# A change to a kernel

A Trainium2 kernel in raw Bass. Each change is traced through the code before it is run; then its result is given, and at the end why.

## The inputs

From the reference program:

~~~python
D_MODEL = 2048
BATCH = 1
SEQ = 256
DEPTH = 1
MEM_LEN = 256
MLA_HEADS = 8
MLA_NOPE_DIM = 128
MLA_ROPE_DIM = 64
MLA_QK_DIM = MLA_NOPE_DIM + MLA_ROPE_DIM
MLA_V_DIM = 128
MLA_Q_RANK = 512
MLA_KV_RANK = 256
SB_HEADS = 8
SB_HEAD_DIM = 128
MLA_OUT = MLA_HEADS * MLA_V_DIM
SB_OUT = SB_HEADS * SB_HEAD_DIM
D_MIX = MLA_OUT + SB_OUT
IN_SPLITS = (MLA_Q_RANK,
             MLA_Q_RANK + MLA_KV_RANK,
             MLA_Q_RANK + MLA_KV_RANK + MLA_ROPE_DIM,
             MLA_Q_RANK + MLA_KV_RANK + MLA_ROPE_DIM + SB_OUT,
             MLA_Q_RANK + MLA_KV_RANK + MLA_ROPE_DIM + 2 * SB_OUT)
IN_COLS = MLA_Q_RANK + MLA_KV_RANK + MLA_ROPE_DIM + 3 * SB_OUT
MEM_HEADS = 4
MEM_HEAD_DIM = 128
N_GROUPS = 4
EXPERTS_PER_GROUP = 8
N_EXPERTS = N_GROUPS * EXPERTS_PER_GROUP
TOP_K = 2
D_EXPERT = 512
Q_BLOCK = 128
ROPE_THETA = 10000.0
EPS = 1e-6
kernel_name = "hymba_mla_stickbreaking_hiermoe_block"
~~~

The reference program's inputs, by name, type and shape:

~~~text
x: float32 [1, 256, 2048]
mem: float32 [1, 256, 2048]
positions: int32 [1, 256]
norm_mix: float32 [1, 2048]
w_in: float32 [1, 2048, 3904]
norm_q_lat: float32 [1, 512]
w_q_b: float32 [1, 512, 1536]
norm_kv_lat: float32 [1, 256]
w_kv_b: float32 [1, 256, 2048]
norm_mla_out: float32 [1, 1024]
norm_sb_out: float32 [1, 1024]
w_out: float32 [1, 2048, 2048]
norm_mem_x: float32 [1, 2048]
norm_mem_src: float32 [1, 2048]
w_mem_q: float32 [1, 2048, 512]
w_mem_kv: float32 [1, 2048, 1024]
w_mem_o: float32 [1, 512, 2048]
norm_ffn: float32 [1, 2048]
w_group: float32 [1, 2048, 4]
b_group: float32 [1, 4]
w_expert_router: float32 [1, 2048, 32]
b_expert: float32 [1, 32]
w_gate: float32 [1, 32, 2048, 512]
w_up: float32 [1, 32, 2048, 512]
w_down: float32 [1, 32, 512, 2048]
norm_final: float32 [2048]
~~~

## The kernel

This version passes the check below. Parts that the changes do not touch are left out, as marked.

~~~python
from contextlib import ExitStack
import concourse.bass as bass
from concourse import mybir
F32 = mybir.dt.float32
F32R = mybir.dt.float32r
I32 = mybir.dt.int32
U32 = mybir.dt.uint32
ALU = mybir.AluOpType
ACT = mybir.ActivationFunctionType
AX = mybir.AxisListType.X
P = 128
SEQ, D = 256, 2048
TT = SEQ // P
KD = D // P
# ... lines 15 to 30 left out
RING = 4
BY_GAIN = 3
LAST_BANKS = [[0, 1, 2, 3], [5, 6, 4, 7]]
X_PARTS = 4
# ... lines 35 to 37 left out
UK = 2
UN = 512
Q_LAT, KV_LAT, SB_Q, SB_K, SB_V, Q_PE, Q_NOPE, K_NOPE, V_MLA = 0, 1, 2, 4, 6, 8, 9, 11, 13
# ... lines 41 to 52 left out
for _c in range(CHUNKS):
    if _c == W_OUT:
        UNITS += [(_c + g, i) for i0, i1 in ((0, 3), (3, 4)) for g in range(2) for i in range(i0, i1)]
    elif _c != W_OUT + 1:
        UNITS += [(_c, i) for i in range(chunk_tiles(_c) // UK)]
POS = {unit: n for n, unit in enumerate(UNITS)}
START = [POS[(c, 0)] for c in range(CHUNKS)]
DONE = [POS[(c, chunk_tiles(c) // UK - 1)] + 1 for c in range(CHUNKS)]
EARLY_AT = [START[W_OUT + 2] + 4 + 2 * n for n in range(12)] + [START[MEM_Q] + 5 + n for n in range(4)]
LATENT = [(c, i) for c in range(Q_PE, MEM_K) for i in range(chunk_tiles(c) // UK)]
MEM_UNITS = [(c, i) for c in (MEM_K, MEM_V) for i in range(KD // UK)]
# ... lines 64 to 67 left out
SPLITS = [("mix", KD), ("q", 4), ("kv", 2), ("mem", KD), ("out", KD), ("memx", KD)]
# ... lines 69 to 74 left out
SPLIT_BANK = []
for _name, _k in SPLITS:
    for _i in range(_k // 2):
        _b = len(SPLIT_BANK)
        SPLIT_BANK.append({"mem": 6 + _b % 2, "out": (7, 7, 7, 7, 7, 7, 4, 5)[_i % 8]}.get(_name, 4 + _b % 4))
def bank_before(b):
    return max([a for a in range(b) if SPLIT_BANK[a] == SPLIT_BANK[b]], default=None)
def layer(nc, x, mem, positions, norm_mix, w_in, norm_q_lat, w_q_b, norm_kv_lat, w_kv_b,
# ... lines 83 to 87 left out
    def S(name):
        if name not in sems:
            sems[name] = ctx.enter_context(nc.semaphore(name))
        return sems[name]
    with ctx:
# ... lines 93 to 104 left out
        x_res = place("x_res", [P, TT, D])
        a_hi_at = at[0]
        a_hi = place("a_hi", [P, KD, SEQ], F32R)
        a_lo_at = at[0]
        a_lo = place("a_lo", [P, KD, SEQ], F32R)
        w_at = at[0]
        w_raw = place("w_raw", [P, RING, UK, UN])
        w_hi = place("w_hi", [P, RING, UK, UN], F32R)
        w_lo = place("w_lo", [P, RING, UK, UN], F32R)
# ... lines 114 to 117 left out
        ident = place("ident", [P, P])
# ... lines 119 to 125 left out
        before = sb_mask[:, 0:P]
        g_nat_at = at[0]
        g_nat = place("g_nat", [86, P])
        g_t = place("g_t", [P, 86])
# ... lines 130 to 155 left out
        o_cat = place("o_cat", [P, TT, D])
        c_q = place("c_q", [P, TT, Q_RANK])
        c_kv = place("c_kv", [P, TT, KV_RANK + ROPE])
        mem_junk = place("mem_junk", [P, D], offset=km_at)
        mem_sb = place("mem_sb", [P, TT, D], offset=o_at)
# ... lines 161 to 166 left out
        down0 = place("down0", [P, 2, D], offset=e_at + 4 * 16 * 1024)
        down1 = place("down1", [P, 2, D], offset=a_lo_at)
# ... lines 169 to 195 left out
        both = place("both", [P, 36], offset=a_hi_at + 15 * 1024)
# ... lines 197 to 200 left out
        comb_0 = place("comb_0", [P, TT, SLOTS], offset=g_nat_at)
        hot = place("hot", [P, TT, SLOTS], offset=g_nat_at + 256)
        hot_f = place("hot_f", [P, 2, TT, SLOTS], offset=above_at)
        turned_6 = place("turned_6", [P, TT + 1, P], offset=mla_mask_at)
        comb = place("comb", [P, TT, NJ, SLOTS], offset=end_at + 6144)
        sg = place("sg", [P, P], offset=end_at + 6144 + 1024)
        act = place("act", [P, P], offset=end_at + 6144 + 1536)
        g_fin = place("g_fin", [P, D], offset=e_at)
        squares = place("squares", [P, UN], offset=w_at)
        squares_v = place("squares_v", [P, UN], offset=w_at + 2048)
        x_gain = place("x_gain", [P, BY_GAIN, UN], offset=w_at + 4096)
        comb_t, act_t = turned_6[:, 0:TT, :], turned_6[:, TT, :]
        x_sum = place("x_sum", [P, TT, D], offset=a_hi_at)
        down_first = place("down_first", [P, 2, D], offset=a_hi_at)
        ps = [ctx.enter_context(nc.psum_tensor(f"ps{i}", [P, 512], F32)) for i in range(8)]
        def unit_src(c, i):
            rows = slice(i * UK * P, (i + 1) * UK * P)
            def cols(w, n0, n=UN):
                return w[0, rows, n0:n0 + n].rearrange("(k p) n -> p k n", p=P)
            def headed(w, width, h0, nh, lo, hi):
                return w[0, rows, h0 * width:(h0 + nh) * width].rearrange(
                    "(k p) (h c) -> p k h c", p=P, c=width)[:, :, :, lo:hi]
            if MEM_K <= c <= MEM_V:
                return [cols(w_mem_kv, (c - MEM_K) * UN)]
            if c < Q_PE:
                n0 = {Q_LAT: 0, KV_LAT: Q_RANK}.get(c, Q_RANK + KV_RANK + ROPE + (c - SB_Q) * UN)
                return [cols(w_in, n0, chunk_cols(c))]
            if c == Q_PE:
                return [headed(w_q_b, HD + ROPE, 0, HEADS, HD, HD + ROPE)]
# ... lines 230 to 235 left out
            if c < MEM_Q:
                q, g = divmod(c - W_OUT, 2)
                rows = slice((g * HEADS + i * UK) * P, (g * HEADS + (i + 1) * UK) * P)
                return [w_out[0, rows, q * UN:(q + 1) * UN].rearrange("(k p) n -> p k n", p=P)]
            if c == MEM_Q:
                return [cols(w_mem_q, 0)]
            return [cols(w_mem_o, (c - MEM_O) * UN)]
# ... lines 243 to 281 left out
        def _(sp):
# ... lines 283 to 293 left out
            def early_piece(n):
                if n == 0:
                    sp.wait_ge(S("split_turned"), SPLIT0["memx"] // 2)
                    sp.wait_ge(S("head_squared"), 4 * HEADS)
                if n < 8:
                    m, k = n // 4, 2 * (n % 4)
                    w = (w_gate, w_up)[m][0, 0].rearrange("(k p) f -> p k f", p=P)
                    k0 = KD // 2 + k
                    sp.dma_start(gu[0][:, 1, m, k:k + 2, :], w[:, k0:k0 + 2, :]).then_inc(
                        S("gu_loaded01"), 16)
                else:
                    j, side = divmod(n - 8, 2)
                    if j == 2 and side == 0:
                        sp.wait_ge(S("w_used"), START[MEM_Q])
                    cols = slice(side * D // 2, (side + 1) * D // 2)
# ... lines 309 to 316 stand in the diff
                if u == RING:
                    load_small()
                if u >= RING:
# ... lines 320 to 325 stand in the diff
                                     src[:, k]).then_inc(S(f"w_loaded{u % RING}"), 16)
                else:
                    sp.dma_start(dst, src).then_inc(S(f"w_loaded{u % RING}"), 16)
                if u in EARLY_AT:
                    early_piece(EARLY_AT.index(u))
            def load_gate_up(e, side, used=None, halves=(0, 1), sides=(0, 1)):
                wg = w_gate[0, e].rearrange("(p k) f -> p (k f)", k=KD)
                wu = w_up[0, e].rearrange("(p k) f -> p (k f)", k=KD)
                half = KD // 2 * FE
                for b in halves:
                    if used is not None:
                        sp.wait_ge(S(f"gu_used{b}"), used)
# ... lines 338 to 353 left out
            sp.wait_ge(S("w_used"), START[MEM_O])
# ... lines 355 to 364 left out
            sp.wait_ge(S("w_split"), len(UNITS))
            load_gate_up(1, 1, halves=(0,), sides=(0,))
            sp.wait_ge(S("w_used"), len(UNITS) - 2)
            load_quarter(0, 1, 1)
            load_quarter(1, 0, 1)
            sp.wait_ge(S("w_used"), len(UNITS))
# ... lines 371 to 422 left out
            for half in range(2):
                cols = slice(half * D // 2, (half + 1) * D // 2)
                for jj in range(2):
                    for b, dst in enumerate((down0, down1)):
# ... lines 427 to 429 left out
                        sp.dma_start(dst[:, jj, cols],
                                     w_down[0, EXPERTS - 1, j * P:(j + 1) * P, cols]).then_inc(
                                         S(f"last_down{half}{jj}"), 16)
            sp.wait_ge(S("gu_used1"), total_1)
            sp.dma_start(g_fin[:, :], norm_final.rearrange("(a d) -> a d", a=1).to_broadcast([P, D])
                         ).then_inc(S("final_gain_loaded"), 16)
            for g, (made, need) in ((0, ("final_scaled", 1)), (2, ("final", 1)),
                                    (1, ("final_scaled", 2)), (3, ("final", 2))):
                sp.wait_ge(S(made), need)
                cols = slice(g * UN, (g + 1) * UN)
                sp.dma_start(out[0, 0:P, cols], x_sum[:, 0, cols]).then_inc(S("stored"), 16)
            for half, (scaled, direct) in enumerate(((BY_GAIN, 3), (BY_GAIN, 5))):
                sp.wait_ge(S("final_scaled"), scaled)
                sp.wait_ge(S("final"), direct)
                cols = slice(half * D // 2, (half + 1) * D // 2)
                sp.dma_start(out[0, P:2 * P, cols], x_sum[:, 1, cols]).then_inc(S("stored"), 16)
            sp.wait_ge(S("stored"), 16 * 6)
        @block.tensor
        def _(pe):
            def split_turn(name, src, k_from=0, k_to=None):
                k0, kn = SPLIT0[name], SPLIT_K[name]
                for kk in range(k_from // 2, (kn if k_to is None else k_to) // 2):
# ... lines 452 to 458 stand in the diff
                            k = 2 * kk + i
                            mm = pe.transpose(ps[SPLIT_BANK[b]][:, i * SEQ + t * P:i * SEQ + (t + 1) * P],
                                              src[:, t, k * P:(k + 1) * P], ident[:, :])
                    mm.then_inc(S("split_turned"), 1)
            def out_turn(n):
                p, b = OUT_PAIRS[n], SPLIT0["out"] // 2 + n
                pe.wait_ge(S("o_copied"), 2 * (p % 4) + 2)
                if n < 6:
                    pe.wait_ge(S("split_lo"), 2 * bank_before(b) + 2)
                for i in range(2):
                    for t in range(TT):
                        k = 2 * p + i
                        mm = pe.transpose(ps[SPLIT_BANK[b]][:, i * SEQ + t * P:i * SEQ + (t + 1) * P],
                                          o_cat[:, t, k * P:(k + 1) * P], ident[:, :])
                mm.then_inc(S("split_turned"), 1)
            def project_units(c, units, a0=0, hi=a_hi, lo=a_lo):
                kn, n = chunk_tiles(c), chunk_cols(c)
                acc = [ps[acc_bank(c) + t] for t in range(TT)]
                for i in units:
                    if i == 0 and c >= 2:
                        pe.wait_ge(*chunk_out(bank_user(c)))
                    u = POS[(c, i)]
                    pe.wait_ge(S("w_rounded"), u + 1)
                    pe.wait_ge(S("w_split"), u + 1)
                    for j in range(UK):
                        k = i * UK + j
                        for t in range(TT):
                            xh = hi[:, a0 + k, t * P:(t + 1) * P]
                            xl = lo[:, a0 + k, t * P:(t + 1) * P]
                            wh, wl = w_hi[:, u % RING, j, 0:n], w_lo[:, u % RING, j, 0:n]
                            pe.matmul(acc[t][:, 0:n], xh, wh, start=(k == 0), stop=False)
                            pe.matmul(acc[t][:, 0:n], xh, wl, start=False, stop=False)
                            mm = pe.matmul(acc[t][:, 0:n], xl, wh, start=False, stop=(k == kn - 1))
                    mm.then_inc(S("w_used"), 1)
            def keep_running(bank, n):
                for _ in range(n):
                    pe.matmul(ps[bank][:, 0:P], ident[:, :], ident[:, :], start=True, stop=True)
            def project(c, a0=0, hi=a_hi, lo=a_lo):
                project_units(c, range(chunk_tiles(c) // UK), a0, hi, lo)
            def turn(c):
# ... lines 499 to 503 left out
                for b in range(1 if c == KV_LAT else 2):
                    m = bank0[c] + b
                    bank = ps[turn_bank(m)]
                    if m >= 4:
                        pe.wait_ge(S("turn_copied"), turn_free(m))
                    for i in range(1 if c == KV_LAT else 2):
                        for t in range(TT):
                            f = 2 * b + i
                            mm = pe.transpose(bank[:, i * SEQ + t * P:i * SEQ + (t + 1) * P],
                                              nat[:, j % 2, t, f * P:(f + 1) * P], ident[:, :])
                    mm.then_inc(S("turned"), 1)
            pe.wait_ge(S("ident_made"), 1)
# ... lines 516 to 528 stand in the diff
                    pe.wait_ge(S("gains_loaded"), 7 * 16)
                    pe.transpose(ps[3][:, 0:86], g_nat[:, :], ident[0:86, 0:86]).then_inc(
                        S("gains_turned"), 1)
            pe.wait_ge(S("consts"), 1)
            for c in range(KV_LAT, Q_PE):
                if c == KV_LAT:
                    pe.wait_ge(S("gains_copied"), 2)
                project(c)
                if c == SB_K + 1:
                    pe.wait_ge(S("turn_copied"), bank0[SB_K])
                    split_turn("kv", c_kv)
                if c == SB_K + 1:
                    pe.wait_ge(S("split_lo"), SPLIT0["q"] + 4)
                if c == SB_V:
                    pe.wait_ge(S("split_lo"), SPLIT0["kv"] + 2)
                if SB_Q <= c - 1 < SB_V:
                    turn(c - 1)
                if c == SB_K:
                    pe.wait_ge(S("turn_copied"), bank0[SB_Q + 1])
                    split_turn("q", c_q)
# ... lines 549 to 551 left out
            for n, (c, i) in enumerate(LATENT):
                if c < K_NOPE:
                    project_units(c, [i], 0, cq_hi, cq_lo)
                else:
                    project_units(c, [i], 0, ckv_hi, ckv_lo)
                if n < KD // 2:
                    split_turn("mem", mem_sb, 2 * n, 2 * n + 2)
# ... lines 559 to 562 left out
            def scores(h):
# ... lines 564 to 573 left out
                for t in range(TT):
                    n = (t + 1) * P
                    o = s[:, 0:P] if t == 0 else s[:, P:BLK]
                    q = slice(t * P, (t + 1) * P)
# ... lines 578 to 581 left out
            def project_out(c, i):
                n = OUT_PAIRS.index(4 * (c - W_OUT) + i)
                pe.wait_ge(S("split_lo"), SPLIT0["out"] + 2 * n + 2)
                project_units(c, [i], HEADS * (c - W_OUT))
            def turn_probs(h):
# ... lines 587 to 589 left out
                for i in range(3):
                    mm = pe.transpose(ps[4][:, i * P:(i + 1) * P], p_mla[:, h % 2, i * P:(i + 1) * P],
                                      ident[:, :])
# ... lines 593 to 602 left out
            def values(h):
# ... lines 604 to 606 left out
                d = slice(h * HD, (h + 1) * HD)
# ... lines 608 to 617 left out
            pe.wait_ge(S("split_lo"), SPLIT0["mem"] + 2)
            project_units(MEM_K, [0])
            pe.wait_ge(S("turn_copied"), bank0[MEM_K])
            scores(0)
            pe.wait_ge(S("split_lo"), SPLIT0["mem"] + KD)
            project_units(MEM_K, [1])
            for h in range(HEADS):
                later(h)
                turn_probs(h)
                if h < HEADS - 1:
                    c, j = MEM_UNITS[2 * h + 2]
                    project_units(c, [j])
# ... lines 630 to 633 left out
                    project_units(c, [j])
# ... lines 635 to 653 left out
            for q in range(1, D // UN):
# ... lines 655 to 657 left out
                split_turn("memx", x_res, 4 * (q - 1), 4 * q)
                project(W_OUT + 2 * q + 1, a0=HEADS)
            pe.wait_ge(S("split_lo"), SPLIT0["memx"] + KD - 4)
            project_units(MEM_Q, range(0, 3), 0, a2_hi, a2_lo)
            pe.wait_ge(*chunk_out(MEM_Q - 1))
            split_turn("memx", x_res, KD - 4, KD)
            project_units(MEM_Q, [3], 0, a2_hi, a2_lo)
            def project_tile(c, i, t, hi, lo):
# ... lines 666 to 668 left out
                pe.wait_ge(S("w_rounded"), u + 1)
                pe.wait_ge(S("w_split"), u + 1)
                for j in range(UK):
                    k = i * UK + j
                    xh, xl = hi[:, k, t * P:(t + 1) * P], lo[:, k, t * P:(t + 1) * P]
                    wh, wl = w_hi[:, u % RING, j, :], w_lo[:, u % RING, j, :]
                    pe.matmul(acc[:, :], xh, wh, start=(k == 0), stop=False)
                    pe.matmul(acc[:, :], xh, wl, start=False, stop=False)
                    mm = pe.matmul(acc[:, :], xl, wh, start=False, stop=(k == kn - 1))
                if t == TT - 1:
                    mm.then_inc(S("w_used"), 1)
                return mm
            def turn_queries(t):
                pe.wait_ge(S(f"queries_copied{t}"), 1)
                for f in range(MEM_HEADS):
                    mm = pe.transpose(ps[5 + t][:, f * P:(f + 1) * P],
                                      nat[:, 1, t, f * P:(f + 1) * P], ident[:, :])
# ... lines 686 to 694 left out
            def mem_turn(t, p):
# ... lines 696 to 699 left out
                for i in range(2):
                    for m in range(2):
                        mm = pe.transpose(ps[4 + 3 * p][:, (2 * i + m) * P:(2 * i + m + 1) * P],
                                          pm[:, p, i, m * P:(m + 1) * P], ident[:, :])
# ... lines 704 to 712 left out
            def memo_turn(t):
                pe.wait_ge(S("mem_o_copied"), t + 1)
                for h in range(MEM_HEADS):
                    mm = pe.transpose(ps[5 + t][:, h * P:(h + 1) * P],
                                      o_mem[:, t, h * HD:(h + 1) * HD], ident[:, :])
# ... lines 718 to 720 left out
            pe.wait_ge(S("split_lo"), SPLIT0["memx"] + KD)
# ... lines 722 to 742 left out
            project_tile(MEM_O, 0, 0, a_hi, memo_lo)
            memo_turn(1)
            project_tile(MEM_O, 1, 0, a_hi, memo_lo).then_inc(S("tile_made"), 1)
            project_tile(MEM_O + 1, 0, 0, a_hi, memo_lo)
            project_tile(MEM_O + 1, 1, 0, a_hi, memo_lo).then_inc(S("tile_made"), 1)
            pe.wait_ge(S("memo_lo"), 2)
            for q in range(2):
                for i in range(2):
                    project_tile(MEM_O + q, i, 1, a_hi, memo_lo)
            def router_turn(q):
                pe.wait_ge(*chunk_out(MEM_O + q))
                for b in range(2):
                    if q >= 1:
                        pe.wait_ge(S("h_copied"), 4 * q - 2 + 2 * b)
                    for i in range(2):
                        for t in range(TT):
                            k = 4 * q + 2 * b + i
                            mm = pe.transpose(ps[4 + b][:, i * SEQ + t * P:i * SEQ + (t + 1) * P],
                                              x_res[:, t, k * P:(k + 1) * P], ident[:, :])
                    mm.then_inc(S("h_turned"), 1)
            def last_turn(t):
                pe.wait_ge(S("h_copied"), 12)
                pe.wait_ge(*((S("tile_added"), 1) if t == 0 else chunk_out(CHUNKS - 1)))
                for i in range(4):
                    k = KD - 4 + i
                    mm = pe.transpose(ps[4 + t][:, i * P:(i + 1) * P], x_res[:, t, k * P:(k + 1) * P],
                                      ident[:, :])
# ... lines 770 to 781 left out
            project_units(MEM_O + 2, [0], lo=memo_lo)
            router_turn(1)
            project_units(MEM_O + 2, [1], lo=memo_lo)
# ... lines 785 to 787 left out
            project_tile(MEM_O + 3, 0, 0, a_hi, memo_lo)
            router_turn(2)
            project_tile(MEM_O + 3, 1, 0, a_hi, memo_lo).then_inc(S("tile_made"), 1)
            pe.wait_ge(S("h_copied"), 8)
            router_logits(1)
            project_tile(MEM_O + 3, 0, 1, a_hi, memo_lo)
            last_turn(0)
            project_tile(MEM_O + 3, 1, 1, a_hi, memo_lo)
# ... lines 796 to 807 left out
            keep_running(1, 6)
# ... lines 809 to 813 left out
            def gather_first():
                pe.wait_ge(S("last_copied"), TT)
                for half in range(2):
                    for t in range(TT):
                        pe.wait_ge(S("hot_0_ready"), t + 1)
                        for g in range(NJ):
                            n0 = g * UN + half * 2 * P
                            mm = pe.matmul(ps[4 + 2 * half][g * SLOTS:(g + 1) * SLOTS, 0:2 * P],
                                           hot_0[:, t, :], x_res[:, t, n0:n0 + 2 * P],
                                           start=(t == 0), stop=(t == TT - 1))
                    mm.then_inc(S("half_gathered" if half == 0 else "gathered"), 1)
                for half in range(2):
                    pe.wait_ge(S("half_copied" if half == 0 else "slots_copied"), 1)
                    for jj in range(2):
                        j = 2 * half + jj
                        mm = pe.transpose(ps[7 - 7 * half][:, jj * P:(jj + 1) * P],
                                          x_slots_0[:, j * P:(j + 1) * P], ident[:, :])
# ... lines 831 to 840 left out
            def gather(n):
                pe.wait_ge(S("hot_ready"), n + 1)
                pe.wait_ge(S("xe_ready"), n)
                for t in range(TT):
                    for g in range(NJ):
                        mm = pe.matmul(ps[4][g * SLOTS:(g + 1) * SLOTS, :].rearrange(
                                           "s (k p) -> s k p", k=4), hot[:, t, :],
                                       x_res[:, t, :].rearrange("q (p k) -> q k p", k=KD)[
# ... lines 849 to 851 left out
            def gather_turn(n):
                pe.wait_ge(S("slots_copied"), n + 1)
                for j in range(NJ):
                    mm = pe.transpose(ps[4][:, j * P:(j + 1) * P], x_slots[:, j * P:(j + 1) * P],
                                      ident[:, :])
                mm.then_inc(S("slots_turned"), 1)
            def gate_up(b, side, loads, first=False):
# ... lines 859 to 864 left out
                for kk in range(KD // 2):
                    k = b * (KD // 2) + kk
                    for j in range(NJ):
                        mm = pe.matmul(
                            ps[5][j * SLOTS:(j + 1) * SLOTS, 0:2 * P].rearrange(
                                "s (m f) -> s m f", m=2),
                            xe[:, k, :], gu[side][:, b, :, kk, j * P:(j + 1) * P],
# ... lines 872 to 875 left out
            def combine(t, g):
                rows = slice(g * SLOTS, (g + 1) * SLOTS)
                return pe.matmul(ps[g][:, :], turned_6[rows, t, :], y_sb[rows, :], start=True, stop=True)
            def expert(n, side, loads, m=None):
# ... lines 880 to 899 left out
                for t in range(TT):
                    mm = pe.transpose(ps[6][:, t * P:(t + 1) * P],
                                      comb[:, t].rearrange("p g s -> p (g s)"), ident[:, :])
                pe.transpose(ps[6][:, TT * P:(TT + 1) * P], act[:, :], ident[:, :]).then_inc(
# ... lines 904 to 921 left out
            def last_expert(n, m):
                def residual(t, g):
                    pe.matmul(ps[LAST_BANKS[t][g]][:, :], ident[:, :], x_sum[:, t, g * UN:(g + 1) * UN],
# ... lines 925 to 935 left out
                def down_half(half, bank):
                    for jj in range(2):
                        pe.wait_ge(S(f"last_down{half}{jj}"), 32)
                        for q in range(2):
                            for b, w in enumerate((down0, down1)):
                                rows = slice((2 * q + b) * SLOTS, (2 * q + b + 1) * SLOTS)
# ... lines 942 to 945 left out
                def combine_half(half, t):
                    for q in range(2):
                        rows = slice(2 * q * SLOTS, 2 * (q + 1) * SLOTS)
# ... lines 949 to 963 left out
                for t in range(TT):
                    mm = pe.transpose(ps[6][:, t * P:(t + 1) * P],
                                      comb[:, t].rearrange("p g s -> p (g s)"), ident[:, :])
# ... lines 967 to 971 left out
                pe.transpose(ps[6][:, TT * P:(TT + 1) * P], act[:, :], ident[:, :]).then_inc(
# ... lines 973 to 996 left out
        def _(sc):
            done = [0]
            def rounded(upto):
                for u in range(done[0], min(upto, len(UNITS))):
                    c, i = UNITS[u]
                    n = chunk_cols(c)
                    per = sum(16 * (UK if len(unit_src(*UNITS[v])[0].shape) == 4 else 1)
                              for v in range(u % RING, u + 1, RING))
                    sc.wait_ge(S(f"w_loaded{u % RING}"), per)
                    if u >= RING:
                        sc.wait_ge(S("w_used"), u - RING + 1)
                    sc.activation(w_hi[:, u % RING, :, 0:n], w_raw[:, u % RING, :, 0:n],
                                  ACT.Copy).then_inc(S("w_rounded"), 1)
                done[0] = max(done[0], upto)
# ... lines 1011 to 1018 left out
            def split_head(name, g0, used=0, a0=0, hi=a_hi, k_from=0, k_to=None):
                k0, kn = SPLIT0[name], SPLIT_K[name]
                if used:
                    sc.wait_ge(S("w_used"), used)
                for k in range(k_from, kn if k_to is None else k_to):
                    b = (k0 + k) // 2
                    sc.wait_ge(S("split_turned"), b + 1)
                    i = k % 2
                    sc.activation(hi[:, a0 + k, :], ps[SPLIT_BANK[b]][:, i * SEQ:(i + 1) * SEQ], ACT.Copy,
                                  scale=1.0 if g0 is None else g_t[:, g0 + k:g0 + k + 1]
                                  ).then_inc(S("split_hi"), 1)
            def out_head(n):
                p, b = OUT_PAIRS[n], SPLIT0["out"] // 2 + n
                sc.wait_ge(S("w_used"), POS[(MEM_V, p)] + 1)
                sc.wait_ge(S("split_turned"), b + 1)
                for i in range(2):
                    k = 2 * p + i
                    sc.activation(a_hi[:, k, :], ps[SPLIT_BANK[b]][:, i * SEQ:(i + 1) * SEQ], ACT.Copy,
                                  scale=g_t[:, 54 + k:55 + k]).then_inc(S("split_hi"), 1)
            def chunk_copy(c, dst, col=None):
                sc.wait_ge(S("w_used"), DONE[c])
                for t in range(TT):
                    ins = sc.activation(dst(t), ps[acc_bank(c) + t][:, 0:chunk_cols(c)], ACT.Copy,
                                        scale=rstd[:, col + t:col + t + 1])
# ... lines 1043 to 1047 left out
                chunk_copy(c, lambda t: nat[:, j % 2, t, :], col)
            def x_squares(q, chunk_junk, tiles=range(TT)):
                for t in tiles:
                    if xsq[0]:
                        sc.wait_ge(S("x_squared"), xsq[0])
                    sc.activation(chunk_junk[:, :], x_res[:, t, q * UN:(q + 1) * UN], ACT.Square,
                                  accum_out=chunk_ss[:, t, q:q + 1]).then_inc(S("x_squared"), 1)
                    xsq[0] += 1
            xsq = [0]
            sc.dma_start(g_nat[0:16, :], norm_mix[0].rearrange("(k p) -> k p", p=P)).then_inc(
                S("mix_gain_loaded"), 16)
            sc.preload_act_table_set("natural_log_exp_and_others")
# ... lines 1060 to 1066 stand in the diff
            sc.activation(g_t[:, 16:86], ps[3][:, 16:86], ACT.Copy).then_inc(S("gains_copied"), 1)
            sc.wait_ge(S("gains_copied"), 2)
            junk = v_mla[:, :, :].rearrange("p t d -> p (t d)")
            for t in range(TT):
                rounded(START[KV_LAT] + 2 * t + 2)
                square(x_res[:, t], sums[:, SS_X + t:SS_X + t + 1], junk)
                sq[0] += 1
                sc.wait_ge(S("squared"), sq[0])
            rounded(DONE[Q_LAT] + RING)
            sc.wait_ge(S("rstd"), 1)
            for c in range(Q_LAT, Q_PE):
                rounded(DONE[c] + RING)
                if c == Q_LAT:
                    chunk_copy(c, lambda t: c_q[:, t, :], SS_X)
                    rounded(DONE[Q_LAT] + RING + 2)
                    sc.wait_ge(*chunk_out(c))
                    squares_of(c_q, SS_Q, junk[:, 0:Q_RANK])
                elif c == KV_LAT:
# ... lines 1085 to 1089 left out
                elif c < SB_V:
# ... lines 1091 to 1099 left out
                if c == SB_K:
                    split_head("q", 48, hi=cq_hi)
                if c == SB_K + 1:
                    split_head("kv", 52, hi=ckv_hi)
            sc.wait_ge(S("rstd"), 3)
            for n, (c, i) in enumerate(LATENT):
                rounded(POS[(c, i)] + RING)
                if n < KD // 2:
                    split_head("mem", 16, START[Q_PE], k_from=2 * n, k_to=2 * n + 2)
                if POS[(c, i)] + 1 < DONE[c]:
                    continue
# ... lines 1111 to 1130 left out
            for i in range(HEADS + 1):
                if i < HEADS:
                    rounded(START[MEM_K] + 2 * i + RING)
                if i >= 1:
# ... lines 1135 to 1138 left out
                    sc.activation(pt_mla[:, :], ps[4][:, 0:BLK], ACT.Copy).then_inc(
# ... lines 1140 to 1146 left out
                if i < HEADS:
# ... lines 1148 to 1151 left out
                    sc.activation(sb_e[:, :], sb_e[:, :], ACT.Exp, scale=-SC_SB).then_inc(
# ... lines 1153 to 1159 left out
                    for t, cols in enumerate((slice(0, P), slice(P, BLK))):
                        ins = sc.activation(p_mla[:, h % 2, cols], p_mla[:, h % 2, cols], ACT.Exp,
# ... lines 1162 to 1181 left out
            def memx_heads(q):
                split_head("memx", 32, hi=a2_hi, k_from=4 * q, k_to=4 * q + 4)
# ... lines 1184 to 1193 left out
            sc.activation(nat[:, 1, 0, :], ps[acc_bank(MEM_Q)][:, :], ACT.Copy,
                          scale=rstd[:, SS_X1:SS_X1 + 1]).then_inc(S("queries_copied0"), 1)
            def mem_exp(t, p):
# ... lines 1197 to 1200 left out
                for i in range(2):
                    h = 2 * p + i
                    ins = sc.activation(pm[:, p, i, :], ps[2 - 2 * t + p][:, i * SEQ:(i + 1) * SEQ],
                                        ACT.Exp, bias=mrow[:, 1, h, t:t + 1], scale=SC_SB,
                                        accum_out=mrow[:, 2, h, t:t + 1])
                ins.then_inc(S("mem_probs"), 1)
            def mem_pt(t, p):
# ... lines 1208 to 1211 left out
                sc.activation(pmt[:, p].rearrange("q i m t -> q (i m t)"), ps[4 + 3 * p][:, :],
                              ACT.Copy).then_inc(S("mem_pt"), 1)
            def memo_high(t):
                sc.wait_ge(S("memo_turned"), t + 1)
                sc.activation(a_hi[:, 0:MEM_HEADS, t * P:(t + 1) * P],
                              ps[5 + t][:, :].rearrange("p (h t) -> p h t", h=MEM_HEADS),
                              ACT.Copy).then_inc(S("memo_hi"), 1)
# ... lines 1219 to 1237 left out
            for i in (2, 3):
                sc.activation(h_t[:, 0, i, :], ps[5][:, i % 2 * SEQ:(i % 2 + 1) * SEQ], ACT.Copy,
                              scale=g_t[:, 78 + i:79 + i]).then_inc(S("h_copied"), 1)
# ... lines 1241 to 1244 left out
            for t in range(TT):
                sc.wait_ge(S("logits"), 4 + t)
                sc.activation(parts[:, t * P:(t + 1) * P], ps[6 + t][:, 0:P], ACT.Copy).then_inc(
                    S("logits_copied"), 1)
            for half, (made, copied) in enumerate((("half_gathered", "half_copied"),
                                                   ("gathered", "slots_copied"))):
                sc.wait_ge(S(made), 1)
                sc.activation(x_slots_0[:, half * 2 * P:(half + 1) * 2 * P], ps[4 + 2 * half][:, 0:2 * P],
                              ACT.Copy).then_inc(S(copied), 1)
# ... lines 1254 to 1257 left out
            def slots_copy(n):
                sc.wait_ge(S("gathered"), n + 1)
                sc.wait_ge(S("slots_turned"), n)
                sc.activation(x_slots[:, :], ps[4][:, :], ACT.Copy).then_inc(S("slots_copied"), 1)
            def expert(n, m=None):
# ... lines 1263 to 1271 left out
                sc.activation(turned_6[:, :, :], ps[6][:, 0:(TT + 1) * P].rearrange(
                    "p (t a) -> p t a", t=TT + 1), ACT.Copy).then_inc(S("bank6_copied"), 1)
                sc.wait_ge(S("down_used1"), n + 1)
                sc.activation(y_sb[:, :], ps[7][:, :], ACT.Copy).then_inc(S("y_copied"), 1)
# ... lines 1276 to 1287 left out
            sc.activation(turned_6[:, 0:TT, :], ps[6][:, 0:TT * P].rearrange("p (t a) -> p t a", t=TT),
                          ACT.Copy).then_inc(S("last_comb_copied"), 1)
# ... lines 1290 to 1293 left out
            sc.activation(turned_6[:, TT, :], ps[6][:, TT * P:(TT + 1) * P], ACT.Copy).then_inc(
                S("bank6_copied"), 1)
            def last_y(half, bank):
# ... lines 1297 to 1299 left out
                sc.activation(y_sb[:, :], ps[bank][:, :], ACT.Copy).then_inc(S("last_y"), 1)
# ... lines 1301 to 1316 left out
            for i, (t, g) in enumerate(((0, 0), (0, 1), (1, 0))):
                sc.wait_ge(S("final_rstd"), t + 1)
                sc.wait_ge(S("gain_applied"), i + 1)
                sc.activation(x_sum[:, t, g * UN:(g + 1) * UN], x_gain[:, i, :], ACT.Copy,
                              scale=rstd[:, t:t + 1]).then_inc(S("final_scaled"), 1)
        @block.vector
        def _(ve):
            done = [0]
# ... lines 1325 to 1329 left out
            def split_w(upto):
                for u in range(done[0], min(upto, len(UNITS))):
                    n = chunk_cols(UNITS[u][0])
                    ve.wait_ge(S("w_rounded"), u + 1)
                    ve.tensor_tensor(w_lo[:, u % RING, :, 0:n], w_raw[:, u % RING, :, 0:n],
                                     w_hi[:, u % RING, :, 0:n], ALU.subtract).then_inc(
                                         S("w_split"), 1)
                done[0] = max(done[0], upto)
            def split_rest(name, g0, a0=0, hi=a_hi, lo=a_lo, k_from=0, k_to=None):
                k0, kn = SPLIT0[name], SPLIT_K[name]
                for k in range(k_from, kn if k_to is None else k_to):
                    b, i = (k0 + k) // 2, k % 2
                    ve.wait_ge(S("split_hi"), k0 + k - i + 2)
                    ve.scalar_tensor_tensor(
                        out=lo[:, a0 + k, :], in0=ps[SPLIT_BANK[b]][:, i * SEQ:(i + 1) * SEQ],
                        scalar=1.0 if g0 is None else g_t[:, g0 + k:g0 + k + 1],
                        in1=hi[:, a0 + k, :], op0=ALU.mult, op1=ALU.subtract).then_inc(
                            S("split_lo"), 1)
            def out_rest(n):
                p, b = OUT_PAIRS[n], SPLIT0["out"] // 2 + n
                ve.wait_ge(S("split_hi"), 2 * b + 2)
                for i in range(2):
                    k = 2 * p + i
                    ve.scalar_tensor_tensor(
                        out=a_lo[:, k, :], in0=ps[SPLIT_BANK[b]][:, i * SEQ:(i + 1) * SEQ],
                        scalar=g_t[:, 54 + k:55 + k], in1=a_hi[:, k, :], op0=ALU.mult,
                        op1=ALU.subtract).then_inc(S("split_lo"), 1)
# ... lines 1357 to 1367 left out
            def rope(dst1, dst2, x1, x2, heads):
                c = rope_cs[:, 0]
                s = rope_cs[:, 1]
                for t in range(TT):
                    cb = c[:, t:t + 1, :].to_broadcast([P, heads, ROPE // 2])
                    sb = s[:, t:t + 1, :].to_broadcast([P, heads, ROPE // 2])
                    n = heads * ROPE // 2
                    a = rt_a[:, 0, 0:n].rearrange("p (h c) -> p h c", h=heads)
                    b = rt_a[:, 1, 0:n].rearrange("p (h c) -> p h c", h=heads)
                    d = rt_a[:, 2, 0:n].rearrange("p (h c) -> p h c", h=heads)
                    e = rt_a[:, 3, 0:n].rearrange("p (h c) -> p h c", h=heads)
                    ve.tensor_tensor(a, x1(t), cb, ALU.mult)
                    ve.tensor_tensor(b, x2(t), sb, ALU.mult)
                    ve.tensor_tensor(d, x2(t), cb, ALU.mult)
                    link(ve.tensor_tensor(e, x1(t), sb, ALU.mult))
                    ve.tensor_tensor(dst1(t), a, b, ALU.subtract)
# ... lines 1384 to 1390 stand in the diff
            from math import pi
            import numpy as np
            half = ROPE // 2
            inv = small[:, 0:half]
            pf = small[:, 32:34]
            ve.wait_ge(S("inv_freq"), 1)
            ve.wait_ge(S("pos_loaded"), 16 * TT)
            link(ve.tensor_copy(pf, pos_i[:, :]))
            turns = place("rope_turns", [P, TT, ROPE // 2], offset=e_at + 84 * 1024)
            for t in range(TT):
                ins = ve.tensor_scalar(rope_cs[:, 1, t, :], inv, pf[:, t:t + 1], None, ALU.mult)
# ... lines 1402 to 1417 left out
            for c in range(Q_LAT, Q_PE):
# ... lines 1419 to 1437 left out
            for n, (c, i) in enumerate(LATENT):
                split_w(POS[(c, i)] + RING)
                if n < KD // 2:
                    split_rest("mem", 16, k_from=2 * n, k_to=2 * n + 2)
# ... lines 1442 to 1452 left out
            ve.wait_ge(S("w_used"), START[MEM_K])
            for i in range(HEADS + 1):
# ... lines 1455 to 1465 left out
                if i < HEADS:
# ... lines 1467 to 1471 left out
                    link(ve.tensor_tensor(sb_b[:, h % 2], sb_b[:, h % 2], sb_l[:, :],
                                          ALU.subtract))
# ... lines 1474 to 1513 left out
            def add_chunk(c, n0):
                ve.wait_ge(S("w_used"), DONE[c])
                for t in range(TT):
                    xs = x_res[:, t, n0:n0 + UN]
                    ins = ve.tensor_tensor(xs, ps[acc_bank(c) + t][:, :], xs, ALU.add)
                ins.then_inc(S("chunk_added"), 1)
            def add_heads(c):
                q, g = divmod(c - W_OUT, 2)
                col = (SS_A, SS_B)[g]
                ve.wait_ge(S("w_used"), DONE[c])
                for t in range(TT):
                    xs = x_res[:, t, q * UN:(q + 1) * UN]
# ... lines 1526 to 1541 left out
            def memx_rests(q):
                split_rest("memx", 32, hi=a2_hi, lo=a2_lo, k_from=4 * q, k_to=4 * q + 4)
# ... lines 1544 to 1561 left out
            def mem_max(t, p):
                ve.wait_ge(S("mem_scored"), 2 * t + p + 1)
                heads = slice(2 * p, 2 * p + 2)
# ... lines 1565 to 1576 left out
            def memo_low(t):
                ve.wait_ge(S("memo_hi"), t + 1)
                cols = slice(t * P, (t + 1) * P)
                ve.scalar_tensor_tensor(out=memo_lo[:, :, cols],
                                        in0=ps[5 + t][:, :].rearrange("p (h t) -> p h t", h=MEM_HEADS),
                                        scalar=1.0, in1=a_hi[:, 0:MEM_HEADS, cols], op0=ALU.mult,
                                        op1=ALU.subtract).then_inc(S("memo_lo"), 1)
# ... lines 1584 to 1587 left out
            ve.wait_ge(S("w_used"), START[MEM_O])
# ... lines 1589 to 1601 left out
            def router_copy(q):
                for i in range(2 if q == 2 else 4):
# ... lines 1604 to 1606 left out
                    ve.tensor_scalar(h_t[:, q % 2, i, :],
                                     ps[4 + i // 2][:, i % 2 * SEQ:(i % 2 + 1) * SEQ],
                                     g_t[:, 70 + 4 * q + i:71 + 4 * q + i], None,
                                     ALU.mult).then_inc(S("h_copied"), 1)
            def add_tile(c, t):
                xs = x_res[:, t, (c - MEM_O) * UN:(c - MEM_O + 1) * UN]
# ... lines 1613 to 1616 left out
            for q in range(2):
                if q == 0:
                    split_w(DONE[MEM_O] + RING - 1)
                ve.wait_ge(S("w_used"), DONE[MEM_O + q])
# ... lines 1621 to 1627 left out
            def last_copy(t):
                ve.wait_ge(S("last_turned"), t + 1)
                ve.wait_ge(S("logits"), 2)
                ve.tensor_tensor(h_t[:, 1, :, t * P:(t + 1) * P],
                                 ps[4 + t][:, :].rearrange("p (i t) -> p i t", i=4),
                                 g_t[:, 82:86].rearrange("p (i a) -> p i a", a=1).to_broadcast([P, 4, P]),
                                 ALU.mult).then_inc(S("last_copied"), 1)
            ve.tensor_tensor(both[:, :], ident[:, 0:36], ident[:, 64:100], ALU.add).then_inc(
# ... lines 1636 to 1640 left out
            ve.wait_ge(S("w_used"), DONE[MEM_O + 3])
# ... lines 1642 to 1701 left out
            ve.tensor_tensor(gx, gl, bc(gm8[:, :, 0:1], TT, GROUPS), ALU.subtract).then_inc(
# ... lines 1703 to 1719 left out
            ve.tensor_tensor(gap.rearrange("p (t a) -> p t a", a=1), em8[:, :, 1:2], em8[:, :, 0:1],
                             ALU.subtract).then_inc(S("second_gap"), 1)
# ... lines 1722 to 1730 left out
            gains = g_t[:, 70:86].rearrange("p (g j) -> p j g", g=NJ)
# ... lines 1732 to 1752 left out
            def pick_hot(n):
# ... lines 1754 to 1762 left out
                scale = rstd[:, SS_X2:SS_X2 + TT].rearrange("p (t a) -> p t a", a=1)
                ve.tensor_tensor(hot[:, :, :], hot[:, :, :], bc(scale, TT, SLOTS), ALU.mult).then_inc(
# ... lines 1765 to 1773 left out
            def add_y(m, t, first=False):
                ve.wait_ge(S("combined"), TT * m + t + 1)
                for g in range(NJ):
                    cols = slice(g * UN, (g + 1) * UN)
                    ins = ve.tensor_tensor(x_sum[:, t, cols], ps[g][:, :],
                                           (x_res if first else x_sum)[:, t, cols], ALU.add)
# ... lines 1780 to 1873 left out
            for t, g in ((0, 2), (0, 3), (1, 1), (1, 2), (1, 3)):
                ve.wait_ge(S("final_rstd"), t + 1)
                cols = slice(g * UN, (g + 1) * UN)
                src = x_sum[:, t, cols] if g in (1, 3) and t else ps[LAST_BANKS[t][g]][:, :]
                ve.scalar_tensor_tensor(out=x_sum[:, t, cols], in0=src, scalar=rstd[:, t:t + 1],
                                        in1=g_fin[:, cols], op0=ALU.mult, op1=ALU.mult).then_inc(
                                            S("final"), 1)
        @block.gpsimd
        def _(gp):
# ... lines 1883 to 1887 left out
            link(gp.memset(ident[:, :], 0.0))
            gp.affine_select(out=ident[:, :], in_=ident[:, :], compare_op=ALU.not_equal, fill=1.0, base=0,
# ... lines 1890 to 1910 left out
            def norms(cols, width, made, count):
                gp.wait_ge(S(made), count)
                for col in cols:
# ... lines 1914 to 1917 left out
            norms([SS_X], D, "squared", TT)
            norms([SS_Q], Q_RANK, "squared", 2 * TT)
            norms([SS_KV], KV_RANK, "squared", 3 * TT)
            norms([SS_MEM], D, "squared", 4 * TT)
# ... lines 1922 to 1934 left out
            norms([SS_X1], D, "sums_made", 2)
# ... lines 1936 to 1952 left out
            norms([SS_X2], D, "sums_made", 3)
            gp.wait_ge(S("rstd"), 7)
            gp.wait_ge(S("final_gain_loaded"), 16)
            for i, (t, g) in enumerate(((0, 0), (0, 1), (1, 0))):
                gp.wait_ge(S("last_added"), i + 1)
                cols = slice(g * UN, (g + 1) * UN)
                gp.tensor_tensor(x_gain[:, i, :], x_sum[:, t, cols], g_fin[:, cols],
                                 ALU.mult).then_inc(S("gain_applied"), 1)
            for t in range(TT):
                gp.wait_ge(S("final_summed"), t + 1)
                link(gp.tensor_scalar(rstd[:, t:t + 1], sums[:, t:t + 1], 1.0 / D, EPS, ALU.mult,
# ... lines 1964 to 1966 left out
_INS = ["x", "mem", "positions", "norm_mix", "w_in", "norm_q_lat", "w_q_b", "norm_kv_lat", "w_kv_b",
# ... lines 1968 to 1970 left out
def kernel(**inputs):
# ... lines 1972 to 1982 left out
    args.append(nc.dram_tensor("out_0", (1, SEQ, D), F32, kind="ExternalOutput").ap())
# ... lines 1984 to 1986 left out
~~~

## The check

Each version is built for the chip and then run in the instruction-level simulator with its race detector on. The run must end, and the outputs must be finite and agree with the reference within bounds. A version can fail by a data race, a semaphore race, a deadlock, NaN or inf, wrong values, a read of memory that it has not written, or a refusal by the build. The simulator fills memory that was never written with NaN and refuses most reads of bytes that still belong to an earlier tile.

## Change 1, to the kernel above

~~~diff
--- before.py
+++ after.py
@@ -309,8 +309,14 @@
                     sp.dma_start((down0, down1)[j // 2][:, j % 2, cols],
                                  w_down[0, j // 2, j * P:(j + 1) * P, cols]).then_inc(
                                      S(f"down_loaded{j}"), 16)
+            for k in range(UK):
+                cols = slice(k * D // 8, (k + 1) * D // 8)
+                sp.dma_start(x_res[:, :, cols], x[0, :, cols].rearrange("(t p) d -> p t d", p=P)
+                             ).then_inc(S(f"x_first{k}"), 16)
+                sp.dma_start(w_raw[:, 0, k, :], w_in[0, k * P:(k + 1) * P, 0:UN]).then_inc(
+                    S("first_loaded" if k == 0 else "w_loaded0"), 16)
             for u, (c, i) in enumerate(UNITS):
-                if u < X_PARTS:
+                if 0 < u < X_PARTS:
                     cols = slice(u * D // X_PARTS, (u + 1) * D // X_PARTS)
                     sp.dma_start(x_res[:, :, cols], x[0, :, cols].rearrange("(t p) d -> p t d", p=P)
                                  ).then_inc(S(f"x_loaded{u}"), 16)
@@ -320,6 +326,8 @@
                     sp.wait_ge(S("w_split"), u - RING + 1)
                 dst = w_raw[:, u % RING, :, 0:chunk_cols(c)]
                 (src,) = unit_src(c, i)
+                if u == 0:
+                    continue
                 if len(src.shape) == 4:
                     for k in range(UK):
                         sp.dma_start(dst[:, k, :].rearrange("p (h c) -> p h c", h=src.shape[2]),
@@ -452,7 +460,9 @@
                     b = k0 // 2 + kk
                     if bank_before(b) is not None:
                         pe.wait_ge(S("split_lo"), 2 * bank_before(b) + 2)
-                    if name == "mix" and kk % 2 == 0:
+                    if name == "mix" and kk < 2:
+                        pe.wait_ge(S(f"x_first{kk}"), 16)
+                    elif name == "mix" and kk % 2 == 0:
                         pe.wait_ge(S(f"x_loaded{kk // 2}"), 16)
                     for i in range(2):
                         for t in range(TT):
@@ -516,13 +526,27 @@
             pe.wait_ge(S("mix_gain_loaded"), 16)
             pe.transpose(ps[2][:, 0:16], g_nat[0:16, :], ident[0:16, 0:16]).then_inc(
                 S("gains_turned"), 1)
+            keep_running(3, 1)
+            split_turn("mix", x_res, 0, 2)
             keep_running(3, 2)
-            for kk in range(2):
-                split_turn("mix", x_res, 2 * kk, 2 * kk + 2)
-            keep_running(3, 5)
+            split_turn("mix", x_res, 2, 4)
+            keep_running(3, 1)
+            def project_first():
+                for k in range(UK):
+                    pe.wait_ge(S("split_lo"), k + 1)
+                    pe.wait_ge(*((S("first_split"), 1) if k == 0 else (S("w_split"), 1)))
+                    for t in range(TT):
+                        xh, xl = a_hi[:, k, t * P:(t + 1) * P], a_lo[:, k, t * P:(t + 1) * P]
+                        pe.matmul(ps[t][:, :], xh, w_hi[:, 0, k, :], start=(k == 0), stop=False)
+                        pe.matmul(ps[t][:, :], xh, w_lo[:, 0, k, :], start=False, stop=False)
+                        mm = pe.matmul(ps[t][:, :], xl, w_hi[:, 0, k, :], start=False, stop=False)
+                mm.then_inc(S("w_used"), 1)
             for i in range(KD // UK):
-                pe.wait_ge(S("split_lo"), 2 * i + 2)
-                project_units(Q_LAT, [i])
+                if i == 0:
+                    project_first()
+                else:
+                    pe.wait_ge(S("split_lo"), 2 * i + 2)
+                    project_units(Q_LAT, [i])
                 for kk in MIX_TURNS[i]:
                     split_turn("mix", x_res, 2 * kk, 2 * kk + 2)
                 if i == 3:
@@ -1060,7 +1084,13 @@
             sc.wait_ge(S("gains_turned"), 1)
             sc.activation(g_t[:, 0:16], ps[2][:, 0:16], ACT.Copy).then_inc(S("gains_copied"), 1)
             sc.wait_ge(S("gains_copied"), 1)
-            for kk in range(KD // 2):
+            for k in range(UK):
+                split_head("mix", 0, k_from=k, k_to=k + 1)
+                sc.wait_ge(S("first_loaded" if k == 0 else "w_loaded0"), 16)
+                sc.activation(w_hi[:, 0, k, :], w_raw[:, 0, k, :], ACT.Copy).then_inc(
+                    S("first_rounded" if k == 0 else "w_rounded"), 1)
+            done[0] = 1
+            for kk in range(1, KD // 2):
                 split_head("mix", 0, k_from=2 * kk, k_to=2 * kk + 2)
                 rounded(kk + 1)
             sc.wait_ge(S("gains_turned"), 2)
@@ -1384,7 +1414,17 @@
                     link(ve.tensor_tensor(dst2(t), d, e, ALU.add))
             rt_a = place("rope_tmp", [P, 4, 256], offset=e_at + 80 * 1024)
             ve.wait_ge(S("gains_copied"), 1)
-            for kk in range(KD // 2):
+            for k in range(UK):
+                ve.wait_ge(S("split_hi"), k + 1)
+                ve.scalar_tensor_tensor(
+                    out=a_lo[:, k, :], in0=ps[SPLIT_BANK[0]][:, k * SEQ:(k + 1) * SEQ],
+                    scalar=g_t[:, k:k + 1], in1=a_hi[:, k, :], op0=ALU.mult,
+                    op1=ALU.subtract).then_inc(S("split_lo"), 1)
+                ve.wait_ge(S("first_rounded" if k == 0 else "w_rounded"), 1)
+                ve.tensor_tensor(w_lo[:, 0, k, :], w_raw[:, 0, k, :], w_hi[:, 0, k, :],
+                                 ALU.subtract).then_inc(S("first_split" if k == 0 else "w_split"), 1)
+            done[0] = 1
+            for kk in range(1, KD // 2):
                 split_rest("mix", 0, k_from=2 * kk, k_to=2 * kk + 2)
                 split_w(kk + 1)
             split_w(DONE[Q_LAT] + RING)
~~~

### Trace

1. The diff, hunk by hunk.
 - SP: before the unit loop, two x pieces of 256 columns (`x_first0`, `x_first1`) and two halves of unit 0 in `w_raw[:, 0, k, :]` (`first_loaded`, then `w_loaded0`). The loop's x piece 0 goes.
 - SP: `if u == 0: continue` drops the old load of unit 0.
 - PE `split_turn`: for "mix" with kk 0 and 1 it waits on `x_first{kk}`.
 - PE: `keep_running` on bank 3 is rearranged, and `project_first` replaces `project_units(Q_LAT, [0])`, using `first_split`, `w_split`, `split_lo` and banks 0 and 1.
 - ACT: head k and rounding k alternate for k = 0, 1, using `split_hi`, `first_rounded` and `w_rounded`.
 - DVE: rest k and weight remainder k alternate, with the wait `split_hi >= k + 1`, and `first_split` and `w_split`.

2. SP loads. D // 8 = 256, so k = 0 writes columns 0:256 (tiles 0 and 1) and k = 1 writes 256:512 (tiles 2 and 3). The loop continues with u = 1, columns 512:1024, up to u = 3, columns 1536:2048. All 2048 columns are covered once. In `split_turn`, kk = 0 reads tiles 0 and 1 after `x_first0`, kk = 1 reads tiles 2 and 3 after `x_first1`, and kk = 2 takes the `elif` and waits on `x_loaded1`. No printed line still waits on `x_loaded0`. The left-out lines could hold such a wait, but none is visible.

3. Do the counts of `w_loaded0` still agree? Unit 0 adds 16 there (its k = 1 half) and 16 to `first_loaded`. For u = 4, `per` sums v = 0 and v = 4, giving 32. The semaphore holds 16 from the k = 1 half plus 16 from unit 4, so 32 means both have landed. ACT waits on `first_loaded >= 16` separately for the k = 0 half. One DMA per semaphore is in flight at each of these waits, so no partial count can be mistaken here.

4. Is slot 0 overwritten early? Unit 4's DMA waits on `w_split >= 1`. That increment now sits on DVE's k = 1 subtraction, which follows its k = 0 subtraction. Each subtraction waited on ACT's rounding (`first_rounded`, then `w_rounded`), so both ACT reads of `w_raw` also precede it. ACT's next write of `w_hi` slot 0, at u = 4, waits on `w_used >= 1`, which is on the last k = 1 matmul. Both reuses are ordered.

5. `continue` also skips `early_piece` for u = 0 and `load_small`. `load_small` runs at u == RING = 4. `EARLY_AT` starts at `START[W_OUT + 2] + 4`, far above 0. Nothing is lost.

6. `project_first`. For k = 0 it waits on `split_lo >= 1` and `first_split >= 1`; for k = 1 on `split_lo >= 2` and `w_split >= 1`. DVE's increments of `split_lo` come one per k in queue order, so value 1 is k = 0. `start` is true at k = 0 for banks 0 and 1 only; k = 1 adds, and `project_units(Q_LAT, [1])` begins at k = 2 with `start=False`. The group stays whole. `w_used` gets one increment, as before. Rounding is covered by the chain through `first_split`.

7. `done[0] = 1` on ACT and on DVE: at kk = 1, `rounded(2)` and `split_w(2)` handle u = 1 only. `w_rounded` and `w_split` are each at 1 after unit 0, so u = 1 raises them to 2, matching `u + 1`.

8. `keep_running(3, ...)` writes bank 3, whose next other use is the transpose of `g_nat` at i == 3, also on PE. ACT reads bank 2 for `g_t[:, 0:16]`. No pair arises there.

9. Is there a cycle of waits? PE's `split_turn` for kk = 0 needs x only, ACT's head 0 needs `split_turned >= 1`, ACT's rounding 0 needs a DMA, DVE's rest 0 needs head 0, and PE needs DVE. SP issues all these DMAs without waiting. The chain moves forward.

10. Now the split bank. Tiles 0 and 1 share bank `SPLIT_BANK[0]`: b = 0, name "mix", so 4 + 0 % 4 = 4. Tile 0 is in columns 0:256 and tile 1 in 256:512, on all 128 partitions. The old DVE code waited on `split_hi >= k0 + k - i + 2`, which is 2 for both k = 0 and k = 1, so DVE touched bank 4 only after ACT had finished both heads. The new line is `ve.wait_ge(S("split_hi"), k + 1)`: 1 for k = 0.

11. Does anything else keep ACT's head 1 away from DVE's rest 0? ACT in order:
 - head 0 reads bank 4 columns 0:256 and raises `split_hi` to 1;
 - it waits on `first_loaded >= 16`, then rounds k = 0 from SBUF to SBUF;
 - `split_head("mix", 0, k_from=1, k_to=2)` waits on `split_turned >= 1`, already met, and reads bank 4 columns 256:512.

 DVE in order: it waits on `split_hi >= 1`, then `scalar_tensor_tensor` reads `ps[SPLIT_BANK[0]][:, 0:SEQ]`, bank 4. Only after that does it wait on `first_rounded`.

 ACT waits on no DVE semaphore between head 0 and head 1. DVE does not wait for head 1 before rest 0. After head 0 the two reads of bank 4 are unordered.

12. Could the rounding act as a fence? It delays head 1 by one ACTIVATE over 512 elements, and rest 0 covers 256 elements from PSUM, so rest 0 may often finish first. That is only timing: if DVE starts late, rest 0 meets head 1. `ve.wait_ge(S("gains_copied"), 1)` bounds only the start from below.

13. Do reads of disjoint columns matter? The Trainium skill's PSUM page says that two engines on the same bank and 32-partition quadrant at once raise a collision, ScalarE read with VectorE read included and disjoint columns included, with wrong data for the readers. Both reads span all four quadrants of bank 4. This is a true unordered conflict.

14. The second pair: rest 1 waits on `split_hi >= 2`, and ACT's next head (k = 2) is in bank 5, so that pair is clear. The kk ≥ 1 units keep the old form. PE's reuse of bank 4 at b = 4 waits on `split_lo >= 2`, which follows both heads.

15. Weighing. Values, counts and reuse of slots agree, and no cycle was found. The one fault is the weakened `split_hi` wait: ACT's head of tile 1 and DVE's rest of tile 0 both read PSUM bank 4 with nothing between them. The forecast is a report of a bank conflict there.

Verdict before the run: it fails with a data race (chance of passing: 14 in 100).

### Result

The version failed with a data race.

~~~text
PsumBankConflict: PSUM bank conflict (core 0): DVE READ(ps4) and the earlier Activation READ(ps4) both use PSUM bank 4, partitions 0-31, and nothing orders them: the earlier instruction is Activation instruction #5 and engine DVE is only synchronized with Activation instructions through #3.
Prior Instruction I-4071 : ACT Activation wait:S[split_turned]>=1 out=[dt.float32r@a_hi_50_set+256:[[4096, 128], [1, 256]]] in=[dt.float32@ps4_set+256:[[512, 128], [1, 256]], 0, dt.float32@g_t_64_set+1:[[86, 128], [1, 1]], 0] func=ActivationFunctionType.Copy  update:S[split_hi]++1
Current Instruction I-5091 : DVE TensorScalarPtr wait:S[split_hi]>=1 out=[dt.float32r@a_lo_51_set:[[4096, 128], [1, 256]]] in=[dt.float32@ps4_set:[[512, 128], [1, 256]], dt.float32@g_t_64_set:[[86, 128], [1, 1]], dt.float32r@a_hi_50_set:[[4096, 128], [1, 256]]] op0=AluOpType.mult reverse0=False op1=AluOpType.subtract reverse1=False apply_transpose=False is_tensor_scalar_addr=False is_scalar_tensor_tensor=True is_tensor_tensor_scan=False negate_second_output=False  update:S[split_lo]++1
~~~

## Trying a fix

Steps 10 and 11 found it: DVE's `split_hi >= 1` in the message orders rest 0 (`ps4`, columns 0:256) after head 0 only, while Activation #5 is head 1 at `ps4_set+256`. Rest 0 needs count 2, as before; ACT's order can stay.

~~~diff
--- before.py
+++ after.py
@@ -1416,5 +1416,5 @@
             ve.wait_ge(S("gains_copied"), 1)
             for k in range(UK):
-                ve.wait_ge(S("split_hi"), k + 1)
+                ve.wait_ge(S("split_hi"), 2)
                 ve.scalar_tensor_tensor(
                     out=a_lo[:, k, :], in0=ps[SPLIT_BANK[0]][:, k * SEQ:(k + 1) * SEQ],
~~~

Count 2 comes from head 1, so both rests of bank 4 follow both heads, and ACT's next head is in bank 5. Head 1 needs only the transposes and the first weight half, never DVE, so no cycle arises. The k = 0 product still does not need the second weight half. What remains is a fault hidden by this early stop, such as a left-out wait on `x_loaded0`; that looks unlikely. Chance of passing: 90 in 100.

The patched version passed the check.

The pass confirms that count 2 on `split_hi` orders both bank 4 reads of each engine, and that no left-out wait on `x_loaded0` blocks the run; the patched version was not run on a chip. The patch cures the fault. It gives up rest 0 beside rounding 0 and its wait on `first_loaded`. "Rest 0 needs count 2" is one choice: ACT could instead wait on `split_lo >= 1` before head 1. If ACT ran both heads before rounding 0, rest 0 would still need count 2, but it would no longer wait behind `first_loaded`.

## Why change 1 failed

The rule is on the Trainium skill's PSUM page: ScalarE and VectorE on one bank and quadrant at once collide, even for two reads of disjoint columns. Before the change `split_rest` protected this pair, with `k0 + k - i + 2` equal to 2 for both tiles.

On a chip, overlapping reads would raise the error and mostly return wrong data, by that page; not run there.

The trace in hindsight. The forecast was right and by the real cause. Steps 10 and 11 decided it, and the patched version, which changes only that wait, passed.

One step is false. Step 5: "`continue` also skips `early_piece` for u = 0 and `load_small`". The test `if u == RING:` with `load_small()` stands before `if u == 0: continue`, so it is not skipped; the harmlessness holds.

Step 6 took banks 0 and 1 as those of `project_units`, but `acc_bank` is left out; the pass bears it out. Step 12's answer that the rounding is only timing and no fence is confirmed: the checker found no order.

To carry over. When a change splits a two-tile PSUM step into single tiles, check whether the old semaphore count also kept a second engine out of the shared bank until the first had read both tiles; disjoint columns and read-only access do not excuse it.
